# A change to a kernel

A Trainium2 kernel in Tile. Each change is traced through the code before it is run; then its result is given, and at the end why.

## The inputs

From the reference program:

~~~python
D_MODEL = 1024
BATCH = 1
SEQ = 2048
DEPTH = 1
HEAD_DIM = 64
FOX_HEADS = D_MODEL // (2 * HEAD_DIM)
FOX_WIDTH = FOX_HEADS * HEAD_DIM
MLA_HEADS = D_MODEL // (2 * HEAD_DIM)
MLA_NOPE_DIM = 64
MLA_ROPE_DIM = 32
MLA_QK_DIM = MLA_NOPE_DIM + MLA_ROPE_DIM
MLA_V_DIM = 64
MLA_WIDTH = MLA_HEADS * MLA_V_DIM
MIX_WIDTH = FOX_WIDTH + MLA_WIDTH
Q_LORA_RANK = 3 * D_MODEL // 8
KV_LORA_RANK = D_MODEL // 4
D_FF = 4 * D_MODEL
BLOCK_Q = 128
ROPE_THETA = 10000.0
EPS = 1e-6
OFF_FQ = 0
OFF_FK = OFF_FQ + FOX_WIDTH
OFF_FV = OFF_FK + FOX_WIDTH
OFF_FF = OFF_FV + FOX_WIDTH
OFF_CQ = OFF_FF + FOX_HEADS
OFF_CKV = OFF_CQ + Q_LORA_RANK
OFF_KR = OFF_CKV + KV_LORA_RANK
IN_COLS = OFF_KR + MLA_ROPE_DIM
kernel_name = "hymba_fox_mla_hybrid_block"
_drawn_inputs = setup_inputs
def setup_inputs(seed: int = 0) -> dict:
    key = jax.random.key(seed)
    ks = jax.random.split(key, 16)
    f32 = jnp.float32
    def w(k, shape, fan_in):
        return jax.random.normal(k, shape, f32) * (fan_in ** -0.5)
    def gain(k, shape):
        return 1.0 + 0.02 * jax.random.normal(k, shape, f32)
    x = jax.random.normal(ks[0], (BATCH, SEQ, D_MODEL), f32)
    offsets = jax.random.randint(ks[1], (BATCH, 1), 0, 64, dtype=jnp.int32)
    positions = jnp.arange(SEQ, dtype=jnp.int32)[None, :] + offsets
    return {
        "x": x,
        "positions": positions,
        "attn_norm_g": gain(ks[2], (DEPTH, D_MODEL)),
        "w_in": w(ks[3], (DEPTH, D_MODEL, IN_COLS), D_MODEL),
        "b_forget": 3.0 + 0.5 * jax.random.normal(ks[4], (DEPTH, FOX_HEADS), f32),
        "q_norm_g": gain(ks[5], (DEPTH, Q_LORA_RANK)),
        "w_uq": w(ks[6], (DEPTH, Q_LORA_RANK, MLA_HEADS * MLA_QK_DIM), Q_LORA_RANK),
        "kv_norm_g": gain(ks[7], (DEPTH, KV_LORA_RANK)),
        "w_ukv": w(ks[8], (DEPTH, KV_LORA_RANK, MLA_HEADS * (MLA_NOPE_DIM + MLA_V_DIM)), KV_LORA_RANK),
        "fox_out_g": gain(ks[9], (DEPTH, FOX_WIDTH)),
        "mla_out_g": gain(ks[10], (DEPTH, MLA_WIDTH)),
        "w_o": w(ks[11], (DEPTH, MIX_WIDTH, D_MODEL), MIX_WIDTH),
        "mlp_norm_g": gain(ks[12], (DEPTH, D_MODEL)),
        "w_up": w(ks[13], (DEPTH, D_MODEL, D_FF), D_MODEL),
        "w_down": w(ks[14], (DEPTH, D_FF, D_MODEL), D_FF),
        "final_norm_g": gain(ks[15], (D_MODEL,)),
    }
def setup_inputs(seed=0):
    import zlib
    import numpy as np
    out = dict(_drawn_inputs(seed))
    spreads = {}
    factors = {'q_norm_g': 4.874,
     'kv_norm_g': 3.222,
     'fox_out_g': 5.255,
     'mla_out_g': 5.031,
     'mlp_norm_g': 3.81,
     'final_norm_g': 2.856}
    for name, (base, spread) in spreads.items():
        noise = np.random.default_rng([zlib.crc32(name.encode()), seed]).standard_normal(out[name].shape)
        drawn = base * np.exp(spread * noise) if base else spread * noise
        out[name] = __import__('jax').numpy.asarray(drawn.astype(out[name].dtype))
    for name, factor in factors.items():
        out[name] = (out[name] * factor).astype(out[name].dtype)
    return out
~~~

## The kernel

This version passes the check below. Parts that the changes do not touch are left out, as marked.

~~~python
import math
from contextlib import ExitStack
import concourse.bass as bass
import concourse.tile as tile
from concourse import mybir
from concourse._compat import with_exitstack
F32 = mybir.dt.float32
F32R = mybir.dt.float32r
BF16 = mybir.dt.bfloat16
I32 = mybir.dt.int32
AF = mybir.ActivationFunctionType
ALU = mybir.AluOpType
AX = mybir.AxisListType
PSUM = bass.MemoryType.PSUM
DRAM = bass.MemoryType.DRAM
P = 128
D = 1024
S = 2048
NT = S // P
KD = D // P
HD = 64
H = 8
ROPE = 32
QKD = 96
RQ = 384
RKV = 256
# ... lines 27 to 29 left out
NC = FF // FC
OFF_FQ, OFF_FK, OFF_FV, OFF_FF, OFF_CQ, OFF_CKV, OFF_KR = 0, 512, 1024, 1536, 1544, 1928, 2184
# ... lines 32 to 35 left out
def f32v(ap):
    return ap.bitcast(F32)
@with_exitstack
def block_kernel(ctx, tc, x, positions, attn_norm_g, w_in, b_forget, q_norm_g, w_uq, kv_norm_g, w_ukv,
# ... lines 40 to 45 left out
    cst = ctx.enter_context(tc.tile_pool(name="cst", bufs=1))
    sml = ctx.enter_context(tc.tile_pool(name="sml", bufs=4))
    drm = ctx.enter_context(tc.tile_pool(name="drm", bufs=1, space=DRAM))
    def scratch(name, shape):
        return drm.tile(shape, F32, name=name)
    ident = cst.tile([P, P], F32, name="ident")
# ... lines 52 to 54 left out
    maskb = cst.tile([P, P], BF16, name="maskb")
    mhalf = cst.tile([P, 16], F32, name="mhalf")
    nc.vector.memset(mhalf, -0.5)
    onecol = cst.tile([P, 1], F32, name="onecol")
    nc.vector.memset(onecol, 1.0)
    def bcast(pool, src, n, name):
        t = pool.tile([P, n], F32, name=name)
        nc.sync.dma_start(t, src.broadcast_to([P, n]))
        return t
    def rstd(ssq, n, w=1):
        v = sml.tile([P, 4], F32, name="rs_v")[:, 0:w]
        nc.vector.tensor_scalar(v, ssq, 1.0 / n, EPS, ALU.mult, ALU.add)
        y = sml.tile([P, 4], F32, name="rs_y")[:, 0:w]
        nc.gpsimd.tensor_tensor(y, v, mhalf[:, 0:w], ALU.pow)
        t = sml.tile([P, 4], F32, name="rs_t")[:, 0:w]
        nc.vector.tensor_tensor(t, y, y, ALU.mult)
        nc.vector.tensor_tensor(t, t, v, ALU.mult)
        nc.vector.tensor_scalar(t, t, -0.5, 1.5, ALU.mult, ALU.add)
        r = sml.tile([P, 4], F32, name="rs_r")[:, 0:w]
        nc.vector.tensor_tensor(r, y, t, ALU.mult)
        return r
    def split_ps(hi, lo, ps, scale=None):
        if scale is None:
            nc.scalar.activation(hi, ps, AF.Copy)
            nc.vector.tensor_tensor(lo, ps, f32v(hi), ALU.subtract)
        else:
            nc.scalar.activation(hi, ps, AF.Copy, scale=scale)
            nc.vector.scalar_tensor_tensor(lo, ps, scale, f32v(hi), ALU.mult, ALU.subtract)
    def split_w(hi, lo, raw, eng="pool"):
        if eng == "pool":
            nc.gpsimd.tensor_scalar(hi, raw, 1.0, 1.0, ALU.mult, ALU.mult)
        else:
# ... lines 87 to 94 stand in the diff
        while True:
            due = [w for w in waiting if all_ or w[0] <= 0]
            if not due:
                return
            waiting.remove(due[0])
            due[0][1]()
    def mm3(ps, lhs, rhs, nk):
        for k in range(nk):
            lh, ll = lhs(k)
            rh, rl = rhs(k)
            nc.tensor.matmul(ps, lh, rh, start=(k == 0), stop=False)
            nc.tensor.matmul(ps, lh, rl, start=False, stop=False)
            nc.tensor.matmul(ps, ll, rh, start=False, stop=(k == nk - 1))
        for w in waiting:
# ... lines 109 to 116 stand in the diff
    fk = [scratch(f"fk{i}", [H, HD, S]) for i in range(2)]
    fv = scratch("fv", [S, H, 2 * HD])
    fb = scratch("fb", [2, P, P])
    krd = [scratch(f"krd{i}", [4, P, P]) for i in range(2)]
    mq = [scratch(f"mq{i}", [H, HD, S]) for i in range(2)]
    mr = [scratch(f"mr{i}", [2, P, S]) for i in range(2)]
    mk = [scratch(f"mk{i}", [H, HD, S]) for i in range(2)]
    mv = scratch("mv", [S, H, 2 * HD])
    mixT = scratch("mixT", [D, S])
    x2d = scratch("x2d", [S, D])
    xd = scratch("xd", [2, 10, P, 4, 4 * P])
    y0 = scratch("y0", [1024, D])
# ... lines 129 to 140 stand in the diff
            self.held[id(t)] = t, n
            return t
        def put(self, *tiles):
            for t in tiles:
                self.free.append(self.held.pop(id(t))[1])
        def ring(self, shape, dt=F32R):
# ... lines 147 to 153 stand in the diff
        s = slice(512 * parts[0], 512 * (parts[-1] + 1))
        tt = slice(4 * parts[0], 4 * (parts[-1] + 1))
        if kind == "fox":
            if a is not None:
                ld(f32v(a[0:HD, s]), fq[0][h, :, s])
                ld(f32v(a[HD:P, s]), fq[1][h, :, s])
                ld(f32v(b[0:HD, s]), fk[0][h, :, s])
                ld(f32v(b[HD:P, s]), fk[0][h, :, s])
                ld(f32v(c[0:HD, s]), fq[0][h, :, s])
                ld(f32v(d[0:HD, s]), fk[1][h, :, s])
        else:
            g, j = divmod(h, 4)
            for q, k, i2 in ((a, b, 0), (c, d, 1)):
                ld(f32v(q[0:HD, s]), mq[i2][h, :, s])
                ld(f32v(q[HD:QKD, s]), mr[i2][g, j * ROPE:(j + 1) * ROPE, s])
                ld(f32v(k[0:HD, s]), mk[i2][h, :, s])
                ld(f32v(k[HD:QKD, s]).rearrange("r (t k) -> r t k", k=P),
                   krd[i2].rearrange("g (t r) k -> r (g t) k", r=ROPE)[:, tt])
        if v is not None:
            load_v(kind, h, v, tt)
    def load_v(kind, h, v, tt):
        nc.sync.dma_start(f32v(v[:, tt]), (fv if kind == "fox" else mv).rearrange("(t p) h d -> h p t d", p=P)[h, :, tt])
    def load_decay(h, c, d):
        nc.gpsimd.memset(f32v(c[HD:HD + 2]), 1.0)
        nc.sync.dma_start(f32v(d[HD:HD + 2, :]).rearrange("i (t k) -> i t k", k=P),
                          fb.rearrange("i (t h) k -> h i t k", h=H)[h])
    def passes(kind, a, b, c, d):
# ... lines 181 to 217 stand in the diff
                src = ang
                for c in TWO_PI_PARTS:
                    nc.vector.scalar_tensor_tensor(r, n, -c, src, ALU.mult, ALU.add)
                    src = r
                if quarter:
                    nc.vector.tensor_scalar(r, r, math.pi / 2, None, ALU.add)
                nc.vector.tensor_scalar(r, r, 3.1415925, -3.1415925, ALU.min, ALU.max)
# ... lines 225 to 365 stand in the diff
                nc.vector.tensor_tensor(e, e, u2, ALU.mult)
                nc.vector.tensor_scalar(e, e, 2.0 / d, None, ALU.add)
# ... lines 368 to 468 stand in the diff
        place = [room[0][:, i] for i in range(4)] + [t[:, i] for t in room[1:] for i in range(2)]
        turns, due = [0], []
        pss = es.enter_context(tc.tile_pool(name="pss", bufs=2, space=PSUM))
        pspt = es.enter_context(tc.tile_pool(name="pspt", bufs=4, space=PSUM))
        def load_head(kind, h):
            if (kind, h) == ("fox", 0):
                tiles = first
                s8.put(*first)
            else:
                tiles = [big([P, S]) for _ in range(4)]
            v = big([P, NT, 2 * HD])
            if h:
                load_parts(kind, h, [*tiles, v], range(4))
# ... lines 482 to 497 left out
        def score_steps(head, qb, st):
            ops, _ = head
# ... lines 500 to 505 left out
            def step(j, c):
                t = QB * qb + j
                k0, k1 = cuts(t)[c]
# ... lines 509 to 523 left out
                src = ps[:, 0:nb, 0:wb]
# ... lines 525 to 529 left out
            def norm(j):
# ... lines 531 to 542 left out
                for c, (k0, k1) in enumerate(cuts(QB * qb + j)):
                    pr = st["p"][j][c][1][:, 0:k1 - k0]
# ... lines 545 to 549 left out
        def value_steps(head, row0, qb, st):
            _, v = head
            nk = QB * qb + QB
            steps = []
            parts = {}
            def step(kt):
# ... lines 556 to 558 left out
                for j in range(j0, QB):
                    k0, prob = [p for p in st["p"][j] if p[0] <= kt * P][-1]
# ... lines 561 to 564 left out
                hi, lo = place[2 * n], place[2 * n + 1]
# ... lines 566 to 568 left out
            def product(kt):
# ... lines 570 to 572 left out
                if kt == 0:
                    st["o"] = pspt.tile([P, 512], F32, name="ps_t")
                hi, lo, o0 = parts.pop(kt)
# ... lines 576 to 587 left out
        def prepare_wo(half):
            raw = s8.get([P, 2, D], F32)
            for k2 in (2 * half, 2 * half + 1):
                nc.sync.dma_start(raw, w_o[2 * k2 * P:(2 * k2 + 2) * P, :].rearrange("(k p) d -> p k d", p=P))
                wh, wl = s8.get([P, 2, D]), s8.get([P, 2, D])
# ... lines 593 to 607 left out
        def add(when, f):
            queue.append((when, len(queue), f))
        for n, (kind, h, qb) in enumerate(order):
# ... lines 611 to 623 left out
                    b += (QB * qb + j + 1) / nch
            at += sum(QB * qb + j + 1 for j in range(QB))
            b = max(at + SLACK, at_v)
            for kt in range(QB * qb + QB):
                add(b, lambda i=kt, u=unit: u["v"][i][0]())
                add(b + BEHIND, lambda i=kt, u=unit: u["v"][i][1]())
                b += min(QB, QB * qb + QB - kt)
            at_v = b
            if (kind, qb) == ("fox", 3) and h == H - 1:
                add(b + 9, lambda: prepare_wo(1))
            if (kind, qb) == ("mla", 1) and h == H - 1:
                add(at, lambda: prepare_wo(0))
        for _, _, f in sorted(queue, key=lambda q: q[:2]):
# ... lines 637 to 664 stand in the diff
        mt = s4.get([P, KD, P], F32)
        nc.sync.dma_start(mt, mixT.rearrange("(k p) s -> p k s", p=P)[:, :, tk(t)])
        sq = s4.get([P, KD, P], F32)
        nc.scalar.activation(sq, mt, AF.Square)
        nc.gpsimd.tensor_tensor(sq[:, 0::2], sq[:, 0::2], sq[:, 1::2], ALU.add)
        nc.gpsimd.tensor_tensor(sq[:, 0::4], sq[:, 0::4], sq[:, 2::4], ALU.add)
        mh, ml = s4.get([P, KD, P]), s4.get([P, KD, P])
        nc.scalar.activation(mh, mt, AF.Copy)
        nc.vector.tensor_tensor(ml, mt, f32v(mh), ALU.subtract)
        s4.put(mt)
        st = [mh, ml]
        def stats():
            pr = bank2()
# ... lines 678 to 687 left out
    def turn(b, j, ha, hb):
        ta, tb = bank2(), bank2()
        for h, tp in ((hb, tb), (ha, ta)):
# ... lines 691 to 740 left out
    def up_prep(s, step):
        raws = wraw[s]
# ... lines 743 to 758 left out
        st = cur.pop()
# ... lines 760 to 762 left out
        xt = s4.get([P, D], F32)
# ... lines 764 to 774 left out
        nc.scalar.activation(hn, xt, AF.Square, accum_out=ssq2[:, t:t + 1])
# ... lines 776 to 795 left out
    draw, dn, held = ([{} for _ in range(2 * NC)] for _ in range(3))
# ... lines 797 to 870 left out
    junk = pz.tile([P, 512], BF16, name="junk2")
# ... lines 872 to 875 left out
        i, half, right = ((1, 0, 0), (4, 1, 0), (6, 0, 1))[n]
# ... lines 877 to 898 left out
    uv = cc2 = None
# ... lines 900 to 906 left out
        hold5 = None
        for i, (qa, qb) in enumerate(ORDER):
# ... lines 909 to 933 left out
            def result(q, a, n):
                g = cc2[:, n]
                nc.vector.tensor_tensor(g, a, ps, ALU.add)
                nc.vector.scalar_tensor_tensor(g, g, 0.0, g, ALU.max, ALU.mult)
                pend.append(lambda b=b, c=c: out_store(b, c, q, g))
# ... lines 939 to 988 left out
    def tadd(a, b_, eng=None):
# ... lines 990 to 1009 left out
        def store():
            nc.sync.dma_start(out[rs, :], t[0])
            s4.put(t[0])
# ... lines 1013 to 1042 left out
        for i, (qa, qb) in enumerate(ORDER):
# ... lines 1044 to 1111 left out
def kernel(**inputs):
# ... lines 1113 to 1119 left out
    for name, a in host.items():
        arrays[f"in_{name}"] = a
        args.append(nc.dram_tensor(f"in_{name}", a.shape, mybir.dt.from_np(a.dtype), kind="ExternalInput").ap())
    args.append(nc.dram_tensor("out_0", (1, S, D), F32, kind="ExternalOutput").ap())
# ... lines 1124 to 1127 left out
~~~

## The check

Each version is built for the chip and then run in the instruction-level simulator with its race detector on. The run must end, and the outputs must be finite and agree with the reference within bounds. A version can fail by a data race, a semaphore race, a deadlock, NaN or inf, wrong values, a read of memory that it has not written, or a refusal by the build. The simulator fills memory that was never written with NaN and refuses most reads of bytes that still belong to an earlier tile. Tile gives a tile its slot at its first write; tiles of one tag take their slots in the order in which the code first writes them, while other ready work may be reordered; a deadlock over slots is found when the kernel is built. The race detector takes semaphore waits and drains, with what follows from them, as order. Queue order serves between TensorE's matmuls and transposes, except in the row-tile case below; on another engine it does not order a compute instruction's write after an earlier compute instruction's read, whatever the distance. It also counts as data races, when nothing orders them, two engines on one PSUM bank and 32-partition quadrant, reads included; two matmuls from different row tiles of one tiling mode into one bank and quadrant; and two Pool instructions in which different Q7 cores both read or both write the same 16 partitions, the cores being counted from each operand's start partition. A wait on an engine's compute instruction covers its earlier compute instructions. Most reads of SBUF or PSUM bytes last written under another tensor's name are refused, padding included.

## Change 1, to the kernel above

~~~diff
--- before.py
+++ after.py
@@ -87,8 +87,7 @@
             nc.scalar.activation(hi, raw, AF.Copy)
         nc.vector.tensor_tensor(lo, raw, f32v(hi), ALU.subtract)
     waiting = []
-    WB = 3
-    DEFER_X, DEFER_C = 2, 3
+    DEFER_C = 3
     def later(n, f):
         waiting.append([n, f])
     def flush(all_=True):
@@ -109,8 +108,6 @@
             w[0] -= 1
     def opd(w, sl=slice(None)):
         return lambda k: (w[0][:, k, sl], w[1][:, k, sl])
-    def opd4(w, sl=slice(None)):
-        return lambda k: (w[0][k // 4][:, k % 4, sl], w[1][k // 4][:, k % 4, sl])
     def tk(i):
         return slice(i * P, (i + 1) * P)
     fq = [scratch(f"fq{i}", [H, HD, S]) for i in range(2)]
@@ -129,12 +126,8 @@
     gd = scratch("gd", [2, NC, 4, P, 2, 512])
     class Slots:
         def __init__(self, name, n):
-            self.name, self.free, self.held, self.pools = name, [], {}, []
-            self.add(n)
-        def add(self, n):
-            n0 = len(self.pools)
-            self.pools += [ctx.enter_context(tc.tile_pool(name=f"{self.name}{n0 + i}", bufs=1)) for i in range(n)]
-            self.free += range(n0, n0 + n)
+            self.name, self.free, self.held = name, list(range(n)), {}
+            self.pools = [ctx.enter_context(tc.tile_pool(name=f"{name}{i}", bufs=1)) for i in range(n)]
         def get(self, shape, dt=F32R):
             n = self.free.pop(0)
             t = self.pools[n].tile(shape, dt, name=f"{self.name}_{n}")
@@ -147,7 +140,6 @@
             t = self.get(shape, dt)
             self.put(t)
             return t
-    s8 = Slots("big", 8)
     def load_parts(kind, h, tiles, parts):
         a, b, c, d, v = tiles
         ld = nc.sync.dma_start
@@ -181,37 +173,66 @@
         if kind == "fox":
             return [(a, b, P), (c, d, HD + 2)]
         return [(a, b, QKD), (a, d, QKD), (c, b, QKD)]
+    ORDER = [("A11", "B11"), ("A12", "B21"), ("S1", "T1"), ("S2", "T2"), ("A22", "T4"), ("S3", "T3"), ("S4", "B22")]
+    COMB = {"S1": ("A21", "A22", ALU.add, "A22"), "S3": ("A11", "A21", ALU.subtract, "A21"),
+            "S2": ("S1", "A11", ALU.subtract, "A11"), "S4": ("A12", "S2", ALU.subtract, "A12"),
+            "T1": ("B12", "B11", ALU.subtract, "B11"), "T3": ("B22", "B12", ALU.subtract, "B12"),
+            "T2": ("B22", "T1", ALU.subtract, "B22"), "T4": ("B21", "T2", ALU.subtract, "B21")}
+    def split(slots, shape, raw, eng=None):
+        hi, lo = slots.get(shape), slots.get(shape)
+        split_to(hi, lo, raw, eng)
+        return hi, lo
+    def split_to(hi, lo, raw, eng=None):
+        nc.scalar.activation(hi, raw, AF.Copy)
+        (eng or nc.vector).tensor_tensor(lo, raw, f32v(hi), ALU.subtract)
+    def combine(raws, q, eng=None, place=None):
+        a, b, op, old = COMB[q]
+        t = raws[old] if place is None else place
+        (eng or nc.gpsimd).tensor_tensor(t, raws[a], raws[b], op)
+        raws[q] = raws.pop(old) if place is None else place
+    s8, s4 = Slots("big", 16), Slots("mid", 18)
+    big = s8.ring
+    def mid(shape, dt=F32):
+        return s4.ring(shape, dt)
     with ExitStack() as es:
         pa = es.enter_context(tc.tile_pool(name="pa", bufs=1))
-        pw = es.enter_context(tc.tile_pool(name="pw", bufs=2))
-        pst = es.enter_context(tc.tile_pool(name="pst", bufs=2))
-        ptp = es.enter_context(tc.tile_pool(name="ptp", bufs=2, space=PSUM))
-        pmm = es.enter_context(tc.tile_pool(name="pmm", bufs=4, space=PSUM))
+        pps = es.enter_context(tc.tile_pool(name="pps", bufs=4, space=PSUM))
+        def bank2():
+            return pps.tile([P, 2, 512], F32, name="mm")
         def load_x(t):
-            xt = pst.tile([P, D], F32, name="xt")
-            nc.sync.dma_start(xt, x[t * P:(t + 1) * P, :])
+            xt = mid([P, D])
+            nc.sync.dma_start(xt, x[tk(t), :])
             return xt
+        def load_g_att():
+            g = s4.get([P, D], F32)
+            nc.sync.dma_start(g, attn_norm_g.broadcast_to([P, D]))
+            return g
         xts = [load_x(0)]
-        g_att = bcast(pa, attn_norm_g, D, "g_att")
-        cc = pa.tile([P, 3 * P + 16], F32, name="cc")
-        nc.sync.dma_start(cc, consts[:, P:])
-        cum_u = cc[:, 0:P]
-        cum_x = cc[:, P:2 * P]
-        inv_freq = cc[:, 3 * P:]
-        nc.vector.tensor_copy(maskb, cc[:, 2 * P:3 * P])
-        cos2 = pa.tile([P, NT, ROPE], F32, name="cos2")
-        sinm = pa.tile([P, NT, ROPE], F32, name="sinm")
+        g_att = load_g_att()
+        misc = s4.get([P, 1024], F32)
+        rope = s4.get([P, 2, NT, ROPE], F32)
+        cos2, sinm = rope[:, 0], rope[:, 1]
+        cum_u, cum_x, inv_freq = misc[:, 0:P], misc[:, P:2 * P], misc[:, 2 * P:2 * P + 16]
+        g_q, g_kv, b_f = misc[:, 272:272 + RQ], misc[:, 656:656 + RKV], misc[:, 912:912 + H]
         krf = pa.tile([P, NT, 40], F32, name="krf")
-        def rope_tables(pool):
-            pos_i = pool.tile([P, NT], I32, name="pos_i")
+        junk = pa.tile([P, D], BF16, name="junk")
+        def load_constants():
+            nc.sync.dma_start(misc[:, 0:2 * P], consts[:, P:3 * P])
+            nc.sync.dma_start(inv_freq, consts[:, 4 * P:])
+            for t, src in ((g_q, q_norm_g), (g_kv, kv_norm_g), (b_f, b_forget)):
+                nc.sync.dma_start(t, src.broadcast_to([P, t.shape[1]]))
+            m = mid([P, P])
+            nc.sync.dma_start(m, consts[:, 3 * P:4 * P])
+            nc.vector.tensor_copy(maskb, m)
+        def rope_tables():
+            pos_i = pa.tile([P, NT], I32, name="pos_i")
             nc.sync.dma_start(pos_i, positions.rearrange("b (t p) -> p (b t)", p=P))
-            pos = pool.tile([P, NT], F32, name="pos")
+            pos = pa.tile([P, NT], F32, name="pos")
             nc.vector.tensor_copy(pos, pos_i)
-            ang = pool.tile([P, NT, 16], F32, name="ang")
+            tmp = s4.get([P, 3, NT, 16], F32)
+            ang, n, r = tmp[:, 0], tmp[:, 1], tmp[:, 2]
             nc.vector.tensor_tensor(ang, pos.unsqueeze(2).broadcast_to([P, NT, 16]),
                                     inv_freq.unsqueeze(1).broadcast_to([P, NT, 16]), ALU.mult)
-            n = pool.tile([P, NT, 16], F32, name="rope_n")
-            r = pool.tile([P, NT, 16], F32, name="rope_r")
             for quarter in (0, 1):
                 nc.vector.tensor_scalar(n, ang, 1.0 / (2 * math.pi), 0.25 * quarter, ALU.mult, ALU.add)
                 nc.vector.tensor_scalar(n, n, RND, -RND, ALU.add, ALU.add)
@@ -225,141 +246,141 @@
                 dst = cos2 if quarter else sinm
                 nc.scalar.activation(dst[:, :, 16:32], r, AF.Sin)
                 nc.vector.tensor_scalar(dst[:, :, 0:16], dst[:, :, 16:32], 1.0 if quarter else -1.0, None, ALU.mult)
-        g_q = bcast(pa, q_norm_g, RQ, "g_q")
-        g_kv = bcast(pa, kv_norm_g, RKV, "g_kv")
-        b_f = bcast(pa, b_forget, H, "b_f")
-        junk = pa.tile([P, D], F32, name="junk")
-        def prep(g):
-            hi, lo = ([s8.get([P, 4, 512]) for _ in range(2)] for _ in range(2))
-            for i in range(4):
-                t = 4 * g + i
-                xt = xts.pop() if xts else load_x(t)
-                ssq = sml.tile([P, 1], F32, name="ssq")
-                nc.scalar.activation(junk, xt, AF.Square, accum_out=ssq)
-                r = rstd(ssq, D)
-                nc.vector.scalar_tensor_tensor(xt, xt, r, g_att, ALU.mult, ALU.mult)
-                def turn(i=i, xt=xt):
-                    tp = ptp.tile([P, KD, P], F32, name="tp")
-                    for k in range(KD):
-                        nc.tensor.transpose(tp[:, k], xt[:, tk(k)], ident)
-                    for n in range(2):
-                        split_ps(hi[n][:, :, tk(i)], lo[n][:, :, tk(i)], tp[:, 4 * n:4 * n + 4])
-                if g == 0:
-                    turn()
-                else:
-                    later(DEFER_X * (i + 1), turn)
-            return hi, lo
-        def load_w(n, nk, src):
-            parts = []
-            step = max(1, 1024 // n)
-            for p0 in range(0, nk, 4):
-                p1 = min(nk, p0 + 4)
-                hi = pw.tile([P, p1 - p0, n], F32R, name="w_hi", bufs=WB)
-                lo = pw.tile([P, p1 - p0, n], F32R, name="w_lo", bufs=WB)
-                parts.append((hi, lo))
-                for k0 in range(p0, p1, step):
-                    k1 = min(p1, k0 + step)
-                    raw = pw.tile([P, k1 - k0, n], F32, name="w_raw", bufs=3)
-                    for c0, ap in src(k0, k1):
-                        if len(ap.shape) == 4:
-                            for k in range(k1 - k0):
-                                d = raw[:, k, :].rearrange("p (h d) -> p h d", d=ap.shape[3])
-                                nc.sync.dma_start(d, ap[:, k])
-                        else:
-                            nc.sync.dma_start(raw[:, :, c0:c0 + ap.shape[2]], ap)
-                    split_w(hi[:, k0 - p0:k1 - p0], lo[:, k0 - p0:k1 - p0], raw)
-            return parts
-        def wop(w, sl=slice(None)):
-            return lambda k: (w[k // 4][0][:, k % 4, sl], w[k // 4][1][:, k % 4, sl])
+            s4.put(tmp)
+        def prep_operands(X, j):
+            for n in range(2):
+                X[f"B{n + 1}{j + 1}"] = [s8.get([P, 4, 512]) for _ in range(2)]
+        def prep(X, t):
+            j, i = t // 4 % 2, t % 4
+            xt = xts.pop() if xts else load_x(t)
+            ssq = sml.tile([P, 1], F32, name="ssq")
+            nc.scalar.activation(junk, xt, AF.Square, accum_out=ssq)
+            nc.vector.scalar_tensor_tensor(xt, xt, rstd(ssq, D), g_att, ALU.mult, ALU.mult)
+            tp = bank2()
+            for k in range(KD):
+                nc.tensor.transpose(tp[:, k // 4, tk(k % 4)], xt[:, tk(k)], ident)
+            for n in range(2):
+                hi, lo = X[f"B{n + 1}{j + 1}"]
+                split_ps(hi[:, :, tk(i)], lo[:, :, tk(i)], tp[:, n].rearrange("p (k s) -> p k s", k=4))
         win = w_in.rearrange("(k p) c -> p k c", p=P)
         uq = w_uq.rearrange("(k p) (h d) -> p k h d", p=P, d=QKD)
         ukv = w_ukv.rearrange("(k p) (h d) -> p k h d", p=P, d=2 * HD)
-        def load_in(*cols):
-            def src(k0, k1):
-                o, r = 0, []
-                for c0, cn in cols:
-                    r.append((o, win[:, k0:k1, c0:c0 + cn]))
-                    o += cn
-                return r
-            return load_w(sum(c[1] for c in cols), KD, src)
-        def to_cT(i, cn, nk, dst):
-            tp = ptp.tile([P, nk, P], F32, name="tp")
+        def load_latent(*cols):
+            n = sum(c[1] for c in cols)
+            parts = []
+            for half in range(2):
+                hi, lo = s8.get([P, 4, n]), s8.get([P, 4, n])
+                parts.append((hi, lo))
+                for k in (0, 2):
+                    raw, o = mid([P, 2, n]), 0
+                    for c0, cn in cols:
+                        nc.sync.dma_start(raw[:, :, o:o + cn], win[:, 4 * half + k:4 * half + k + 2, c0:c0 + cn])
+                        o += cn
+                    split_w(hi[:, k:k + 2], lo[:, k:k + 2], raw)
+            return parts
+        def load_heads(nk, src, d0, d1, h0, h1):
+            n = (h1 - h0) * (d1 - d0)
+            raw = mid([P, nk, n])
             for k in range(nk):
-                nc.tensor.transpose(tp[:, k], cn[:, k * P:(k + 1) * P], ident)
-            split_ps(dst[0][:, :, tk(i)], dst[1][:, :, tk(i)], tp)
-        def latents(g, hT):
-            cq = [pa.tile([P, 3, 512], F32R, name=f"cq{i}") for i in range(2)]
-            ck = [pa.tile([P, 2, 512], F32R, name=f"ck{i}") for i in range(2)]
-            for w, n, nn, gg, dst in ((load_in((OFF_CQ, RQ)), RQ, RQ, g_q, cq),
-                                      (load_in((OFF_CKV, 288), (OFF_FF, 8)), RKV, 296, g_kv, ck)):
-                for i in range(4):
-                    ps = pmm.tile([P, 512], F32, name="mm")
-                    mm3(ps[:, 0:nn], opd4(hT, tk(i)), wop(w), KD)
-                    ssq = sml.tile([P, 1], F32, name="ssq")
-                    nc.scalar.activation(junk[:, 0:n], ps[:, 0:n], AF.Square, accum_out=ssq)
-                    r = rstd(ssq, n)
-                    cn = pst.tile([P, n], F32, name="cn", bufs=4)
-                    nc.vector.scalar_tensor_tensor(cn, ps[:, 0:n], r, gg, ALU.mult, ALU.mult)
-                    if nn > n:
-                        nc.vector.tensor_copy(krf[:, 4 * g + i], ps[:, n:nn])
-                    later(DEFER_C, lambda i=i, cn=cn, n=n, dst=dst: to_cT(i, cn, n // P, dst))
+                nc.sync.dma_start(raw[:, k].rearrange("p (h d) -> p h d", d=d1 - d0), src[:, k, h0:h1, d0:d1])
+            hi, lo = s4.get([P, nk, n]), s4.get([P, nk, n])
+            split_w(hi, lo, raw)
+            return hi, lo
+        def latent(X, t, w, n, nn, gain, dst):
+            j, i = t // 4 % 2, t % 4
+            ps = bank2()[:, 0]
+            mm3(ps[:, 0:nn], lambda k: [a[:, k % 4, tk(i)] for a in X[f"B{k // 4 + 1}{j + 1}"]],
+                lambda k: [a[:, k % 4] for a in w[k // 4]], KD)
+            ssq = sml.tile([P, 1], F32, name="ssq")
+            nc.scalar.activation(junk[:, 0:n], ps[:, 0:n], AF.Square, accum_out=ssq)
+            cn = s4.get([P, n], F32)
+            nc.vector.scalar_tensor_tensor(cn, ps[:, 0:n], rstd(ssq, n), gain, ALU.mult, ALU.mult)
+            if nn > n:
+                nc.vector.tensor_copy(krf[:, t], ps[:, n:nn])
+            def turn():
+                tp = bank2()[:, 0]
+                for k in range(n // P):
+                    nc.tensor.transpose(tp[:, tk(k)], cn[:, tk(k)], ident)
+                split_ps(dst[0][:, :, tk(i)], dst[1][:, :, tk(i)], tp[:, 0:n].rearrange("p (k s) -> p k s", s=P))
+                s4.put(cn)
+            later(DEFER_C, turn)
+            flush(False)
+        def store_rows(ps, sc, dst, h0, tok):
+            hi, lo = mid([P, 2, 512], F32R), mid([P, 2, 512], F32R)
+            split_ps(hi, lo, ps, sc)
+            for s, dd in ((hi, dst[0]), (lo, dst[1])):
+                nc.scalar.dma_start(dd[h0:h0 + 4, :, tok].rearrange("(m h) d s -> (h d) m s", m=2), f32v(s))
+        def mla_rows(g, c, nk, w, dst, sc):
+            for half in range(2):
+                wh, wl = w[half]
+                ps = bank2()
+                for m in range(2):
+                    mm3(ps[:, m], lambda k: (wh[:, k, tk(m)], wl[:, k, tk(m)]), lambda k: (c[0][:, k], c[1][:, k]), nk)
                     flush(False)
-            return cq, ck
-        def store_rows(ps, sc, dst, h0, g):
-            sh = pst.tile([P, 512], F32R, name="st_hi", bufs=3)
-            sl = pst.tile([P, 512], F32R, name="st_lo", bufs=3)
-            split_ps(sh, sl, ps, sc)
-            for s, dd in ((sh, dst[0]), (sl, dst[1])):
-                nc.scalar.dma_start(dd[h0:h0 + 2, :, g * 512:(g + 1) * 512].rearrange("h d s -> (h d) s"), f32v(s))
-        def store_v(ps, n, dst, t, h0):
-            st = pst.tile([P, n, 2 * HD], F32R, name="st_v", bufs=3)
-            split_ps(st[:, :, 0:HD], st[:, :, HD:2 * HD], ps.rearrange("p (h d) -> p h d", d=HD))
-            nc.scalar.dma_start(dst[t * P:(t + 1) * P, h0:h0 + n, :], f32v(st))
-        def fox_qk(g, hT, c):
-            w = load_in((256 * c, 256))
-            dst, sc = (fq, 0.125) if c < 2 else (fk, None)
-            for m in range(2):
-                ps = pmm.tile([P, 512], F32, name="mm")
-                mm3(ps, wop(w, tk(m)), opd4(hT), KD)
-                store_rows(ps, sc, dst, (4 * c + 2 * m) % H, g)
+                store_rows(ps, sc, dst, 4 * half, slice(512 * g, 512 * g + 512))
+        def mla_v(g, ck, w):
+            for n in range(2):
+                ps = bank2()
+                for m in range(2):
+                    i = 2 * n + m
+                    mm3(ps[:, m], opd(ck, tk(i)), opd(w), 2)
+                    flush(False)
+                    st = mid([P, H, 2 * HD], F32R)
+                    split_ps(st[:, :, 0:HD], st[:, :, HD:], ps[:, m].rearrange("p (h d) -> p h d", d=HD))
+                    nc.scalar.dma_start(mv[tk(4 * g + i)], f32v(st))
+        def mla_qrope(g, cq, w):
+            pr = bank2()
+            for i in range(4):
+                t = 4 * g + i
+                ps = bank2()[:, 0, 0:256]
+                mm3(ps, opd(cq, tk(i)), opd(w), 3)
+                pq = ps.rearrange("p (h r) -> p h r", r=ROPE)
+                tmp = s4.get([P, 2, H, ROPE], F32)
+                ro, rt = tmp[:, 0], tmp[:, 1]
+                def tb(a):
+                    return a.unsqueeze(1).broadcast_to([P, H, a.shape[-1]])
+                nc.vector.tensor_tensor(ro, pq, tb(cos2[:, t]), ALU.mult)
+                nc.vector.tensor_tensor(rt[:, :, 0:16], pq[:, :, 16:32], tb(sinm[:, t, 0:16]), ALU.mult)
+                nc.vector.tensor_tensor(rt[:, :, 16:32], pq[:, :, 0:16], tb(sinm[:, t, 16:32]), ALU.mult)
+                nc.gpsimd.tensor_tensor(ro, ro, rt, ALU.add)
+                def turn(i=i, ro=ro, tmp=tmp):
+                    for q in range(2):
+                        nc.tensor.transpose(pr[:, q, tk(i)], ro[:, 4 * q:4 * q + 4].rearrange("p h r -> p (h r)"), ident)
+                    s4.put(tmp)
+                later(2, turn)
                 flush(False)
-        def fox_v(g, hT, c):
-            w = load_in((OFF_FV + 256 * c, 256))
-            for i in range(4):
-                ps = pmm.tile([P, 512], F32, name="mm")
-                mm3(ps[:, 0:256], opd4(hT, tk(i)), wop(w), KD)
-                store_v(ps[:, 0:256], 4, fv, 4 * g + i, 4 * c)
-                flush(False)
+            def store():
+                hi, lo = mid([P, 2, 512], F32R), mid([P, 2, 512], F32R)
+                split_ps(hi, lo, pr, mscale)
+                for s, dd in ((hi, mr[0]), (lo, mr[1])):
+                    nc.scalar.dma_start(dd[:, :, 512 * g:512 * g + 512].rearrange("q p s -> p q s"), f32v(s))
+            later(2, store)
         def rotary_keys(g):
             ts4 = slice(4 * g, 4 * g + 4)
-            kro = pst.tile([P, 4, ROPE], F32, name="kro", bufs=1)
-            krt = pst.tile([P, 4, ROPE], F32, name="krt", bufs=1)
+            tmp = s4.get([P, 4, 4, ROPE], F32)
+            kro, krt, kh, kl = (tmp[:, n] for n in range(4))
             nc.vector.tensor_tensor(kro, krf[:, ts4, 0:32], cos2[:, ts4], ALU.mult)
             nc.vector.tensor_tensor(krt[:, :, 0:16], krf[:, ts4, 16:32], sinm[:, ts4, 0:16], ALU.mult)
             nc.vector.tensor_tensor(krt[:, :, 16:32], krf[:, ts4, 0:16], sinm[:, ts4, 16:32], ALU.mult)
             nc.vector.tensor_tensor(kro, kro, krt, ALU.add)
-            pk = ptp.tile([P, P], F32, name="tp")
+            pk = bank2()[:, 0, 0:P]
             nc.tensor.transpose(pk, kro.rearrange("p t r -> p (t r)"), ident)
-            kh = pst.tile([P, P], F32R, name="kh", bufs=1)
-            kl = pst.tile([P, P], F32R, name="kl", bufs=1)
-            split_ps(kh, kl, pk)
-            nc.scalar.dma_start(krd[0][g], f32v(kh))
-            nc.scalar.dma_start(krd[1][g], f32v(kl))
-        def forget_gates(pf):
-            def tl(name, dt=F32):
-                return pf.tile([P, P], dt, name=name)
-            z = tl("z")
+            kh, kl = (a.rearrange("p t r -> p (t r)") for a in (kh, kl))
+            split_ps(kh.bitcast(F32R), kl.bitcast(F32R), pk)
+            nc.scalar.dma_start(krd[0][g], kh)
+            nc.scalar.dma_start(krd[1][g], kl)
+            s4.put(tmp)
+        def forget_gates():
+            tmp = s4.get([P, 6, P], F32)
+            z, e, u, u2, fh, fl = (tmp[:, n] for n in range(6))
             nc.vector.tensor_tensor(z.rearrange("p (t h) -> p t h", h=H), krf[:, :, 32:40],
                                     b_f.unsqueeze(1).broadcast_to([P, NT, H]), ALU.add)
-            e = tl("e")
             nc.vector.tensor_scalar(e, z, -1.0, None, ALU.mult)
             nc.vector.tensor_tensor(e, z, e, ALU.min)
             nc.scalar.activation(e, e, AF.Exp)
-            u = tl("u")
             nc.vector.tensor_scalar(u, e, 2.0, None, ALU.add)
             nc.vector.reciprocal(u, u)
             nc.vector.tensor_tensor(u, e, u, ALU.mult)
-            u2 = tl("u2")
             nc.vector.tensor_tensor(u2, u, u, ALU.mult)
             nc.vector.tensor_scalar(e, u2, 2.0 / 17, 2.0 / 15, ALU.mult, ALU.add)
             for d in (13, 11, 9, 7, 5, 3, 1):
@@ -368,101 +389,190 @@
             nc.vector.tensor_tensor(e, e, u, ALU.mult)
             nc.vector.tensor_scalar(z, z, 0.0, None, ALU.min)
             nc.vector.tensor_tensor(z, z, e, ALU.subtract)
-            pt = ptp.tile([P, 512], F32, name="tp")
-            nc.tensor.matmul(pt[:, 0:1], z, onecol, start=True, stop=True)
-            nc.vector.tensor_copy(u[:, 0:1], pt[:, 0:1])
+            pf = bank2()
+            nc.tensor.matmul(pf[:, 0, 0:1], z, onecol, start=True, stop=True)
+            nc.vector.tensor_copy(u[:, 0:1], pf[:, 0, 0:1])
             nc.vector.tensor_copy(u2, u[:, 0:1].broadcast_to([P, P]))
-            pF = ptp.tile([P, 512], F32, name="tp")
-            nc.tensor.matmul(pF[:, 0:P], z, cum_u, start=True, stop=False)
-            nc.tensor.matmul(pF[:, 0:P], cum_x, u2, start=False, stop=True)
-            fh, fl = tl("fh", F32R), tl("fl", F32R)
-            split_ps(fh, fl, pF[:, 0:P], -1.0)
-            nc.scalar.dma_start(fb[0], f32v(fh))
-            nc.scalar.dma_start(fb[1], f32v(fl))
+            nc.tensor.matmul(pf[:, 1, 0:P], z, cum_u, start=True, stop=False)
+            nc.tensor.matmul(pf[:, 1, 0:P], cum_x, u2, start=False, stop=True)
+            split_ps(fh.bitcast(F32R), fl.bitcast(F32R), pf[:, 1, 0:P], -1.0)
+            nc.scalar.dma_start(fb[0], fh)
+            nc.scalar.dma_start(fb[1], fl)
+            s4.put(tmp)
         mscale = 1.0 / math.sqrt(QKD)
-        def mla_rows(g, c, nk, src, dst, sc):
-            w = load_w(512, nk, lambda k0, k1: [(0, src[:, k0:k1, :, 0:HD])])
-            for m in range(4):
-                ps = pmm.tile([P, 512], F32, name="mm")
-                mm3(ps, wop(w, tk(m)), opd(c), nk)
-                store_rows(ps, sc, dst, 2 * m, g)
-                flush(False)
-        def mla_v(g, ck):
-            w = load_w(512, 2, lambda k0, k1: [(0, ukv[:, k0:k1, :, HD:2 * HD])])
-            for i in range(4):
-                ps = pmm.tile([P, 512], F32, name="mm")
-                mm3(ps, opd(ck, tk(i)), wop(w), 2)
-                store_v(ps, H, mv, 4 * g + i, 0)
-                flush(False)
-        def mla_qrope(g, cq):
-            w = load_w(256, 3, lambda k0, k1: [(0, uq[:, k0:k1, :, HD:QKD])])
-            pr = ptp.tile([P, 2, 512], F32, name="tp")
-            for i in range(4):
-                t = 4 * g + i
-                ps = pmm.tile([P, 512], F32, name="mm")
-                mm3(ps[:, 0:256], opd(cq, tk(i)), wop(w), 3)
-                pq = ps[:, 0:256].rearrange("p (h r) -> p h r", r=ROPE)
-                ro = pst.tile([P, H, ROPE], F32, name="ro", bufs=4)
-                rt = pst.tile([P, H, ROPE], F32, name="rt")
-                def tb(a):
-                    return a.unsqueeze(1).broadcast_to([P, H, a.shape[-1]])
-                nc.vector.tensor_tensor(ro, pq, tb(cos2[:, t]), ALU.mult)
-                nc.vector.tensor_tensor(rt[:, :, 0:16], pq[:, :, 16:32], tb(sinm[:, t, 0:16]), ALU.mult)
-                nc.vector.tensor_tensor(rt[:, :, 16:32], pq[:, :, 0:16], tb(sinm[:, t, 16:32]), ALU.mult)
-                nc.gpsimd.tensor_tensor(ro, ro, rt, ALU.add)
-                def turn(i=i, ro=ro):
-                    for q in range(2):
-                        nc.tensor.transpose(pr[:, q, tk(i)], ro[:, 4 * q:4 * q + 4].rearrange("p h r -> p (h r)"), ident)
-                later(2, turn)
-                flush(False)
-            def store():
-                for q in range(2):
-                    sh = pst.tile([P, 512], F32R, name="st_hi", bufs=3)
-                    sl = pst.tile([P, 512], F32R, name="st_lo", bufs=3)
-                    split_ps(sh, sl, pr[:, q], mscale)
-                    nc.scalar.dma_start(mr[0][q, :, g * 512:(g + 1) * 512], f32v(sh))
-                    nc.scalar.dma_start(mr[1][q, :, g * 512:(g + 1) * 512], f32v(sl))
-            later(2, store)
-        hT = prep(0)
-        with tc.tile_pool(name="prope", bufs=1) as prope:
-            rope_tables(prope)
-        for g in range(4):
-            if g == 3:
+        def turn_operands(X):
+            raws = {}
+            for q in ("B11", "B12", "B21", "B22"):
+                raws[q] = s8.get([P, 4, 512], F32)
+                nc.gpsimd.tensor_tensor(raws[q], f32v(X[q][0]), f32v(X[q][1]), ALU.add)
+            for q in ("T1", "T3", "T2", "T4"):
+                combine(raws, q, nc.vector)
+            return raws
+        fraw, fop = {}, {}
+        def fox_load(c):
+            fraw[c] = {}
+            for q in ("A11", "A12", "A21", "A22"):
+                i, j = int(q[1]) - 1, int(q[2]) - 1
+                fraw[c][q] = t = s4.get([P, 4, 256], F32)
+                nc.sync.dma_start(t, win[:, 4 * j:4 * j + 4, 512 * c + 256 * i:512 * c + 256 * (i + 1)])
+        def fox_prep(n):
+            c, i = divmod(n, 7)
+            if c > 2:
+                return
+            raws = fraw[c]
+            q = ORDER[i][0]
+            fop[c, q] = split(s4, [P, 4, 256], raws[q])
+            if i == 1:
+                combine(raws, "S1", place=s4.get([P, 4, 256], F32))
+                combine(raws, "S3")
+                combine(raws, "S2")
+                combine(raws, "S4")
+            elif i:
+                s4.put(raws.pop(q))
+        def fox(g0, X, ahead):
+            uv, gs = s8.get([P, 2, 2, 512], F32), s8.get([P, 2, 2, 512], F32)
+            u, v = uv[:, 0], uv[:, 1]
+            add = nc.vector.tensor_tensor
+            hold5 = None
+            for n in range(21):
+                c, i = divmod(n, 7)
+                qa, qb = ORDER[i]
+                fox_prep(n + 2)
+                (wh, wl), (xh, xl) = fop.pop((c, qa)), X[qb]
+                ps = bank2()
+                if c < 2:
+                    for m in range(2):
+                        mm3(ps[:, m], lambda k: (wh[:, k, tk(m)], wl[:, k, tk(m)]), lambda k: (xh[:, k], xl[:, k]), 4)
+                else:
+                    pv = ps.rearrange("p a (b f) -> p (a b) f", f=256)
+                    for m in range(4):
+                        mm3(pv[:, m], lambda k: (xh[:, k, tk(m)], xl[:, k, tk(m)]), lambda k: (wh[:, k], wl[:, k]), 4)
+                s4.put(wh, wl)
+                def result(fi, tj, a, slot):
+                    g = gs[:, slot]
+                    add(g, a, ps, ALU.add)
+                    if c < 2:
+                        store_rows(g, 0.125 if c == 0 else None, (fq, fk)[c], 4 * fi,
+                                   slice(512 * (g0 + tj), 512 * (g0 + tj) + 512))
+                        return
+                    for m in range(2):
+                        st = mid([P, 2, 4, 2 * HD], F32R)
+                        split_ps(st[:, :, :, 0:HD], st[:, :, :, HD:],
+                                 g[:, m].rearrange("p (b h d) -> p b h d", b=2, d=HD))
+                        t0 = 512 * (g0 + tj) + 256 * m
+                        nc.scalar.dma_start(fv[t0:t0 + 256, 4 * fi:4 * fi + 4].rearrange("(b p) h d -> p b h d", p=P),
+                                            f32v(st))
+                if i == 0:
+                    nc.scalar.activation(u, ps, AF.Copy)
+                elif i == 1:
+                    result(0, 0, u, 1)
+                elif i == 2:
+                    hold5 = ps
+                elif i == 3:
+                    add(u, u, ps, ALU.add)
+                    add(v, u, hold5, ALU.add)
+                elif i == 4:
+                    add(u, u, ps, ALU.add)
+                elif i == 5:
+                    result(1, 1, v, 0)
+                    result(1, 0, u, 1)
+                else:
+                    result(0, 1, v, 0)
+                if c == 2:
+                    s8.put(*X.pop(qb))
+                elif i == 3:
+                    fox_load(c + 1)
+                ahead(c, i)
+            s8.put(uv, gs)
+        wcq = load_latent((OFF_CQ, RQ))
+        Xn = {}
+        first = None
+        def ahead(p, c, i):
+            nonlocal wcq, g_att, first
+            if c < 2:
+                return
+            if p == 0:
+                if i == 0:
+                    g_att = load_g_att()
+                elif i in (1, 3):
+                    prep_operands(Xn, i // 2)
+                if 2 <= i < 6:
+                    prep(Xn, 8 + 2 * (i - 2))
+                    prep(Xn, 9 + 2 * (i - 2))
+                if i == 5:
+                    wcq = load_latent((OFF_CQ, RQ))
+            elif i == 1:
                 first = [s8.get([P, S]) for _ in range(4)]
-            cq, ck = latents(g, hT)
-            fox_qk(g, hT, 0)
-            if g == 3:
-                load_parts("fox", 0, [*first, None], range(3))
-            fox_qk(g, hT, 1)
-            mla_rows(g, cq, 3, uq, mq, mscale)
-            nxt = prep(g + 1) if g < 3 else None
-            rotary_keys(g)
-            fox_qk(g, hT, 2)
-            if g == 3:
-                with tc.tile_pool(name="pfg", bufs=1) as pf:
-                    forget_gates(pf)
-            mla_qrope(g, cq)
-            fox_qk(g, hT, 3)
-            mla_rows(g, ck, 2, ukv, mk, None)
-            if g == 3:
-                load_parts("fox", 0, [*first, None], [3])
+                load_parts("fox", 0, [*first, None], range(2))
+                load_parts("fox", 0, [*first, None], range(2, 4))
                 load_decay(0, *first[2:])
-            fox_v(g, hT, 0)
-            mla_v(g, ck)
-            fox_v(g, hT, 1)
+        for p in range(2):
+            X, Xn = Xn, {}
+            g0 = 2 * p
+            wuq = wqr = None
+            cq = [[s8.get([P, 3, 512]) for _ in range(2)] for _ in range(2)]
+            for i in range(8):
+                if p == 0:
+                    if i % 4 == 0:
+                        prep_operands(X, i // 4)
+                    prep(X, i)
+                latent(X, 8 * p + i, wcq, RQ, RQ, g_q, cq[i // 4])
+                if i == 0 and p == 0:
+                    load_constants()
+                if i == 1:
+                    wuq = [load_heads(3, uq, 0, HD, 4 * n, 4 * n + 4) for n in range(2)]
+                    wqr = load_heads(3, uq, HD, QKD, 0, H)
+                if i == 3 and p == 0:
+                    rope_tables()
+            s4.put(g_att)
+            for w in wcq:
+                s8.put(*w)
+            wck = load_latent((OFF_CKV, 288), (OFF_FF, 8))
             flush()
-            for t in hT:
-                s8.put(*t)
-            hT = nxt
+            for n in range(2):
+                mla_rows(g0 + n, cq[n], 3, wuq[n:] if False else wuq, mq, mscale)
+            for n in range(2):
+                mla_qrope(g0 + n, cq[n], wqr)
+            ck = [[s4.get([P, 2, 512]) for _ in range(2)] for _ in range(2)]
+            latent(X, 8 * p, wck, RKV, 296, g_kv, ck[0])
+            latent(X, 8 * p + 1, wck, RKV, 296, g_kv, ck[0])
+            for w in (*wuq, wqr):
+                s4.put(*w)
+            for c in cq:
+                s8.put(*c)
+            raws = turn_operands(X)
+            wuk = load_heads(2, ukv, 0, HD, 0, H)
+            wuv = load_heads(2, ukv, HD, 2 * HD, 0, H)
+            fox_load(0)
+            for i in range(2, 8):
+                latent(X, 8 * p + i, wck, RKV, 296, g_kv, ck[i // 4])
+            for w in wck:
+                s8.put(*w)
+            s8.put(*X.pop("B12"))
+            for q in ("T1", "T2", "T4", "T3"):
+                X[q] = split(s8, [P, 4, 512], raws[q])
+                s8.put(raws[q])
+            wk = [(wuk[0][:, :, 256 * n:256 * n + 256], wuk[1][:, :, 256 * n:256 * n + 256]) for n in range(2)]
+            mla_rows(g0, ck[0], 2, wk, mk, None)
+            flush()
+            for n in range(2):
+                rotary_keys(g0 + n)
+            mla_rows(g0 + 1, ck[1], 2, wk, mk, None)
+            s4.put(*wuk)
+            fox_prep(0)
+            if p:
+                forget_gates()
+            mla_v(g0, ck[0], wuv)
+            fox_prep(1)
+            mla_v(g0 + 1, ck[1], wuv)
+            s4.put(*wuv, *ck[0], *ck[1])
+            fox(g0, X, lambda c, i: ahead(p, c, i))
+        flush()
+        s4.put(misc, rope)
     go = cst.tile([P, KD], F32, name="go")
     nc.sync.dma_start(go[:, 0:4], fox_out_g.rearrange("o (k p) -> p (o k)", p=P))
     nc.sync.dma_start(go[:, 4:8], mla_out_g.rearrange("o (k p) -> p (o k)", p=P))
     QB = 4
-    s8.add(8)
-    s4 = Slots("mid", 18)
-    big = s8.ring
-    def mid(shape, dt=F32):
-        return s4.ring(shape, dt)
     with ExitStack() as es:
         sma = es.enter_context(tc.tile_pool(name="sma", bufs=4))
         room = [s8.get([P, 4, 512]), s4.get([P, 2, 512]), s4.get([P, 2, 512])]
@@ -637,28 +747,12 @@
             f()
         for t, sl in zip(room, (s8, s4, s4)):
             sl.put(t)
-    ORDER = [("A11", "B11"), ("A12", "B21"), ("S1", "T1"), ("S2", "T2"), ("A22", "T4"), ("S3", "T3"), ("S4", "B22")]
     pz = ctx.enter_context(tc.tile_pool(name="pz", bufs=1))
-    COMB = {"S1": ("A21", "A22", ALU.add, "A22"), "S3": ("A11", "A21", ALU.subtract, "A21"),
-            "S2": ("S1", "A11", ALU.subtract, "A11"), "S4": ("A12", "S2", ALU.subtract, "A12"),
-            "T1": ("B12", "B11", ALU.subtract, "B11"), "T3": ("B22", "B12", ALU.subtract, "B12"),
-            "T2": ("B22", "T1", ALU.subtract, "B22"), "T4": ("B21", "T2", ALU.subtract, "B21")}
     ssq2 = pz.tile([P, NT], F32, name="ssq2")
     pcs = [ctx.enter_context(tc.tile_pool(name=f"pc{i}", bufs=1, space=PSUM)) for i in range(4)]
     def bank2():
         pcs.append(pcs.pop(0))
         return pcs[-1].tile([P, 2, 512], F32, name="mm")
-    def split(slots, shape, raw, eng=None):
-        hi, lo = slots.get(shape), slots.get(shape)
-        split_to(hi, lo, raw, eng)
-        return hi, lo
-    def split_to(hi, lo, raw, eng=None):
-        nc.scalar.activation(hi, raw, AF.Copy)
-        (eng or nc.vector).tensor_tensor(lo, raw, f32v(hi), ALU.subtract)
-    def combine(raws, q, eng=None):
-        a, b, op, place = COMB[q]
-        (eng or nc.gpsimd).tensor_tensor(raws[place], raws[a], raws[b], op)
-        raws[q] = raws.pop(place)
     g_m = pz.tile([P, D], F32, name="g_m")
     nc.sync.dma_start(g_m, mlp_norm_g.broadcast_to([P, D]))
     def fetch(t, first):
~~~

### Trace

1. The diff, hunk by hunk.
- `WB`, `DEFER_X` and `opd4` go; `DEFER_C = 3` stays.
- `Slots` loses `add`. The pools are made once: `s8, s4 = Slots("big", 16), Slots("mid", 18)`, now before the projection phase.
- `ORDER`, `COMB`, `split`, `split_to` and `combine` (with a new `place`) move up.
- Pools `pw`, `pst`, `ptp` and `pmm` go; `pps` has 4 tiles of two banks.
- `g_q`, `g_kv`, `b_f`, `cum_u`, `cum_x` and `inv_freq` become slices of one s4 tile `misc`, filled by `load_constants()`; `cos2` and `sinm` become `rope`; `junk` becomes BF16.
- `prep`, `latent`, the weight loaders, the stores, the rotary code and the gates use s8 and s4 slots.
- The fox projections become a seven-product scheme, `fox`, run over two halves `p` of 1024 tokens.
- The later copies of the moved helpers go, and so do `s8.add(8)` and the late `s4`.

2. s8 slots for p = 0. `wcq` holds 4, `cq` 4, and `prep_operands` at i = 0 and i = 4 holds 4 each: 16 of 16. `s8.put(*w)` frees 4 and `wck` takes 4. Putting `cq` frees 4 and the four `raws` take them. Putting `wck` and `B12` frees 6, and each T split takes 2 and returns 1, which leaves 2 for `uv, gs`. At c = 2 two come back per product: i = 1 gives `prep_operands` its 4, i = 3 the next 4, and i = 5 gives `load_latent` its 4. At p = 1, X (8), `wcq` (4) and `cq` (4) make 16 again, and `first` finds 4 free at i = 1. No pop meets an empty list.

3. s4 slots, tightest places. Before the later latents, `misc`, `rope`, 4 `ck`, 2 pending `cn`, `wuk` 2, `wuv` 2 and `fox_load(0)` 4 make 16. Latent 2 takes one (17). Latent 3 takes the eighteenth, and its `flush(False)` then returns the first `cn`. Each later latent touches 18 and falls to 17. In the following `mla_rows`, the two `mm3` calls before `store_rows` run two turns, so 3 are free when `hi, lo = mid(...), mid(...)` runs, and the two differ. `fox_prep(1)` reaches 17, and the single free slot serves `st` in `mla_v` one tile at a time. Inside `fox` the count runs between about 7 and 13. The counts hold.

4. Is the seven-product algebra right? `T1` lands on B11's raw tile, `T3` on B12's, `T2` on B22's and `T4 = B21 - T2` on B21's. The results are u = P1; C11 = u + P2; u += P4; v = u + P3; u += P5; C22 = v + P6; C21 = u + P6; C12 = v + P7. With this sign of T4 those are the four blocks. `S1` gets its own place, so `A22` survives for product 5. The c = 2 branch swaps the operands of every product and keeps the sums. Values are consistent.

5. PSUM. Four two-bank tiles are all eight banks of 2 KiB. `hold5` lives from i = 2 to `add(v, u, hold5, ALU.add)` at i = 3; at c = 2 two `tp` tiles come between, so three others are still available. In `pv`, two groups share a bank, but each ends before the next `start`. That start clears bits, not data, as the Trainium skill's PSUM page states. No fault found here.

6. Each new name: who writes its bytes before the first read? `g_q, g_kv, b_f = misc[:, 272:272 + RQ], ...` are views of `misc = s4.get([P, 1024], F32)`. `get` writes nothing. The printed writers of `misc` are the DMAs in `load_constants`, including `nc.sync.dma_start(t, src.broadcast_to([P, t.shape[1]]))` for `(g_q, q_norm_g)`. The old code issued `g_q = bcast(pa, q_norm_g, RQ, "g_q")` before any latent.

The new trip at p = 0, i = 0 is, in code order: `prep_operands(X, 0)`; `prep(X, 0)`; `latent(X, 8 * p + i, wcq, RQ, RQ, g_q, cq[i // 4])`; only then `if i == 0 and p == 0: load_constants()`.

7. Is the read inside `latent` perhaps deferred? Only the transpose and split sit in `turn`, which goes to `later(DEFER_C, turn)`. The line `nc.vector.scalar_tensor_tensor(cn, ps[:, 0:n], rstd(ssq, n), gain, ALU.mult, ALU.mult)` stands in the body and is emitted at the call, with `gain` equal to `misc[:, 272:656]`. So the first latent reads 384 columns of `misc` before any instruction in program order writes that tile.

8. Could dependency tracking put the DMA first? Dependencies follow code order. The DMA comes after the read, so it would be the write of a write-after-read pair, and nothing makes the read wait for it. Could an earlier tile have filled the bytes? `misc` is the third distinct s4 slot: `load_x(0)` takes slot 0 and returns it to the back, `g_att` takes 1 and `misc` takes 2. That pool has had no tenant. A tile's slot also comes only with its first write, which in code order comes after this read. The read meets memory nobody wrote. The finding holds on every schedule.

9. The other views. `prep` uses `g_att`, loaded by `load_g_att()` beforehand. `inv_freq` is read in `rope_tables` at i = 3, after the load at i = 0. `g_kv` is first read with `wck`, `b_f` and `cum_u` in `forget_gates` at p = 1, `cos2` in `mla_qrope` after `rope_tables`, and `krf` after the eight latents that fill its half. Only `g_q` on the first trip is early.

10. Space: s8 has 16 × 8192 bytes and s4 18 × 4096, the sizes the passing version also held in its attention phase. The printed `pa` tiles add 2560 + 2048 + 64 + 64 = 4736 bytes. The printed `pz` tiles, opened beside the same slots in the passing version, take 64 + 4096 + 1024 = 5184. The projection phase therefore asks no more than what fitted.

11. Weighing: slots, banks, algebra and space close. The certain fault is the first latent's read of `g_q` ahead of `load_constants()`. NaN in `cn` would only follow from that read, and a refusal at build would rest on builder behaviour not shown here. The forecast is a read of memory never written.

Verdict before the run: it reads memory that it has not written, or goes out of bounds (chance of passing: 4 in 100).

### Result

The version read memory that it had not written, or went out of bounds.

~~~text
RuntimeError: Attempt to read data for sbuf tensor mid_2_204 (id: 13) accessed memory that's uninitialized
~~~

## Trying a fix

Step 6 already found this fault. In `mid_2_204`, `mid_2` is the s4 slot that step 8 counts for `misc`; its `g_q` columns 272 to 655 are unwritten at the first latent. The repair must issue `load_constants()` before that call; after `prep(X, 0)` suffices, since no prep reads `misc`.

~~~diff
--- before.py
+++ after.py
@@ -517,7 +517,7 @@
                         prep_operands(X, i // 4)
                     prep(X, i)
-                latent(X, 8 * p + i, wcq, RQ, RQ, g_q, cq[i // 4])
                 if i == 0 and p == 0:
                     load_constants()
+                latent(X, 8 * p + i, wcq, RQ, RQ, g_q, cq[i // 4])
                 if i == 1:
                     wuq = [load_heads(3, uq, 0, HD, 4 * n, 4 * n + 4) for n in range(2)]
~~~

The gain's DMA now precedes its first reader in code order, so the read waits for it. The mask's ring tile comes before the first `cn`; far more than two s4 slots are free there, so counts and space are unchanged. The other views of `misc` are read later still. The remaining risk is a second fault in the projection phase that the first one hid, since the run stopped near its start; the counts found none. Chance of passing: 80 in 100.

The patched version passed the check.

The run confirms the patch, and the only hunk was tested alone; the patched version was not run on a chip. It cures the fault: the q gain is now loaded before the read that uses it. It gives up no part of the change. It moves the other loads of `load_constants` and the mask copy ahead of the first latent too, but of `misc` that latent reads only the gain. The printed code shows no other place to mend.

## Why change 1 failed

The stated check refuses most reads of memory never written, this one included. Tile takes dependencies from code order, so a later write in code order cannot serve an earlier read. Before the change, `bcast` allocated `g_q` and issued its load in one call, so `g_q` could not be named before its load was traced. `misc` parts the two.

On a chip (not run), the load would be traced after the read, so the read gets whatever bytes SBUF holds and the q gain of that token tile would be wrong. The code settles that harm.

The trace in hindsight. Steps 6 to 8 decided it, and they hold. Recounted: columns 272 to 655 are 384; s8 holds 16 of 16 in the first half; s4 peaks at 18; `pa` totals 4736 bytes and the printed `pz` tiles 5184. One count in step 3 is false, though harmless: inside `fox` the held s4 slots do not stay at about 7 or more, since the last products of c = 2 have no further `fox_load` and the count falls to 3 at p = 0 and to 2 at p = 1. The patched version, which only moves the `load_constants()` call, also bears out that the slots, the banks and the seven-product algebra hold in the simulator.

To carry over. When separate constant loads are gathered into one function that fills slices of a shared tile, find the first call in program order that reads each slice and check that the load is traced before it, loop trip zero included.
